# A change to a kernel

A Trainium2 kernel in raw Bass. Each change is traced through the code before it is run; then its result is given, and at the end why.

## The inputs

From the reference program:

~~~python
D_MODEL = 2048
BATCH = 1
SEQ = 256
DEPTH = 1
MIX_WIDTH = D_MODEL
RWKV_WIDTH = MIX_WIDTH // 2
RWKV_HEAD = 64
RWKV_HEADS = RWKV_WIDTH // RWKV_HEAD
DECAY_LORA = 64
AAA_LORA = 64
GATE_LORA = 160
RWKV_LN_EPS = 64e-5
ATT_WIDTH = MIX_WIDTH - RWKV_WIDTH
ATT_HEAD = 128
ATT_HEADS = ATT_WIDTH // ATT_HEAD
ATT_KV_HEADS = 2
IDX_HEADS = 16
IDX_HEAD = 64
TOPK_MAX = 256
Q_BLOCK = 128
ROPE_THETA = 500000.0
N_MEM = 256
CROSS_HEADS = 4
CROSS_HEAD = 128
D_FF = 4 * D_MODEL
NORM_EPS = 1e-5
RWKV_SPLITS = (RWKV_WIDTH, RWKV_WIDTH, RWKV_WIDTH, DECAY_LORA, AAA_LORA, GATE_LORA)
ATT_SPLITS = (ATT_WIDTH, ATT_KV_HEADS * ATT_HEAD, ATT_KV_HEADS * ATT_HEAD,
              IDX_HEADS * IDX_HEAD, IDX_HEAD, IDX_HEADS)
RWKV_COLS = sum(RWKV_SPLITS)
ATT_COLS = sum(ATT_SPLITS)
IN_COLS = RWKV_COLS + ATT_COLS
GRID_W = 64
CTX_LEN = 256
N_MIXERS = 3
N_MOD = 6
EPS = 1e-6
NEG_INF = -1e30
D_FF_2 = 5632
FFN_CONV = 3
CHUNK = 128
A_WIDTH = 2 * D_MODEL
A_GROUPS = 16
NA_HEADS = 16
def setup_inputs(seed=0):
    out = dict(first_inputs(seed))
    for name, value in second_inputs(seed + 1).items():
        if name != "x":
            out[name + "_2"] = value
    return out
def setup_inputs(seed=0):
    import zlib
    import numpy as np
    out = dict(_drawn_inputs(seed))
    spreads = {}
    factors = {'a0': 3.11,
     'k_k': 3.615,
     'lnx_w': 5.928,
     'lnx_b': 6.297,
     'norm_cross': 8.0,
     'norm_mem': 8.0,
     'norm_mlp': 7.546,
     'ffn_conv_b_2': 5.219}
    for name, (base, spread) in spreads.items():
        noise = np.random.default_rng([zlib.crc32(name.encode()), seed]).standard_normal(out[name].shape)
        drawn = base * np.exp(spread * noise) if base else spread * noise
        out[name] = jnp.asarray(drawn.astype(out[name].dtype))
    for name, factor in factors.items():
        out[name] = (out[name] * factor).astype(out[name].dtype)
    return out
~~~

## The kernel

This version passes the check below. Parts that the changes do not touch are left out, as marked.

~~~python
from contextlib import ExitStack
import numpy as np
import concourse.bass as bass
from concourse import mybir
F32 = mybir.dt.float32
F32R = mybir.dt.float32r
I32 = mybir.dt.int32
U8 = mybir.dt.uint8
ALU = mybir.AluOpType
ACT = mybir.ActivationFunctionType
AX_X = mybir.AxisListType.X
P = 128
# ... lines 13 to 17 left out
CH = 64
# ... lines 19 to 57 left out
    def wait(self, eng, g, i, name):
        eng.wait_ge(self.sems[g], len(self.names) * i + self.order(i).index(name) + 1)
# ... lines 60 to 64 left out
def make_mixers(nc, at, sem, A, K, e):
    proj, par, col, one, ps, ident, act_in = (e[x] for x in "proj par col one ps ident act_in".split())
    apart, preload = e["apart"], e["preload"]
    O1, O2, O3 = e["O_HI"], e["O_ACT"] + 16 * K, e["O_KV"]
    lanes = range(2)
# ... lines 70 to 72 left out
    OS = O2 + 11 * K + 640
# ... lines 74 to 77 left out
        return [at(f"{name}{q}", shape, first[q] if q < 2 else OR + 12 * K + 9 * K * (q - 2) + off) for q in range(4)]
    ar = sets("ar", [P, 2, T], 0, (OA, OA + 2 * K))
    bk = sets("bk", [P, 2, T], 2 * K, (OA + 4 * K, OA + 6 * K))
    gg = sets("gg", [P, T], 5 * K, (O3 + 5 * K + 512, OS))
    bo = sets("bo", [P, T], 6 * K, (OS + K, OS + 2 * K))
    e1 = sets("e1", [P, 4, CH + 1], 7 * K, (O3 + 6 * K + 512, OS + 3 * K))
    rk = sets("rk", [P, 8], 7 * K + 1088, (e["O_HL"] + 9 * K + 768, e["O_HL"] + 9 * K + 800))
    W = 9 * K
    OP = OR + 36 * K
    def temps(name, shape, early, early_stride, late, late_stride):
        first, rest = lane(name + "_", shape, early, early_stride), lane(name, shape, late, late_stride)
        return [first, rest, rest, rest]
    tb = temps("tb", [P, 2, T], OT0, 6 * K, OP, W)
    kk = temps("kk", [P, T], OT0 + 2 * K, 6 * K, OP + 2 * K, W)
    aa = temps("aa", [P, T], OT0 + 3 * K, 6 * K, OP + 3 * K, W)
    sg = temps("sg", [P, T], OT0 + 4 * K, 6 * K, OP + 4 * K, W)
    cs = temps("cs", [P, T], OT0 + 5 * K, 6 * K, OP + 5 * K, W)
    am = temps("am", [P, T], O2, 4 * K, OP + 6 * K, W)
    kq = temps("kq", [P, T], O2 + K, 4 * K, OP + 7 * K, W)
    bp = temps("bp", [P, T], O2 + 2 * K, 4 * K, OP + 8 * K, W)
    e2 = temps("e2", [P, T], O2 + 3 * K, 4 * K, OR + 34 * K, K)
    OC = OP + 18 * K
    tm = temps("tm", [P, 3, 2, P], OT0, 6 * K, OC, 3 * K)
    aw = temps("aw", [P, 2, 2, P], OT0 + 3 * K, 6 * K, OC + 6 * K, 2 * K)
    lm = lane("lm", [P, 2, 4, P], OC + 10 * K, 4 * K)
    xx = lane("xx", [P, 2, 4, CH], OC + 18 * K, 2 * K)
    pp = lane("pp", [P, 4, CH], OC + 22 * K, K)
    mt = lane("mt", [P, 2, CH], OC + 24 * K, K)
    st = lane("st", [P, 2, CH], OC + 24 * K + 512, K)
    pa = lane("pa", [P, 2, 2, P], O2, 2 * K)
    nn = lane("nn", [P, 3, CH], O2 + 4 * K, 768)
    r2 = lane("r2", [P, T], O2 + 5 * K + 512, K)
    y1 = lane("y1", [P, T], O2 + 7 * K + 512, K)
    yq = lane("yq", [P, T], O2 + 9 * K + 512, K)
    rv = lane("rv", [P, 8], O2 + 11 * K + 512, 32)
    mk = at("mk", [P, 9, P], O3)
    blk = at("blk", [P, 2, P], O3 + 4 * K + 512)
    m_tri = mk[:, 0:1, :].to_broadcast([P, 4, P])
    m_start = mk[:, 7:9, :].rearrange("p a b -> p (a b)")
    i64 = par[:, COL["i64"]:COL["i64"] + CH]
    omka = par[:, COL["spare"] + 16:COL["spare"] + 16 + RWT]
    OW = e["O_ACT"] + 16 * K
    tab = at("tab", [P, 4, T], OW)
    tp = at("tp", [P, 3, T], OW + 4 * K)
    posi = at("posi", [P, T], OW + 7 * K, I32)
    kd = at("kd", [P, 2, T], OW + 8 * K)
    rel = lane("rel", [P, 2, 384], OW + 10 * K, 3 * K)
    ki2 = at("ki2", [P, T], OA)
    sc = at("sc", [P, 384], OA + K)
    wk = at("wk", [P, 384], OA + 2 * K + 512)
    rt = lane("rt", [P, 2, T], OA + 4 * K, 2 * K)
    bias = at("bias", [P, 384], e["O_HL"] + 8 * K)
    wi = at("wi", [P, 2, 16], e["O_HL"] + 9 * K + 512)
    m8 = at("m8", [P, 2, 8], e["O_HL"] + 9 * K + 640)
    OT = O1 + 20 * K
    sm = [at(f"sm{j}", [P, 384], OT + 1536 * j) for j in range(8)]
    pt = [at(f"pt{j}", [P, 3, P], OT + 12 * K + 1536 * j) for j in range(2)]
    sx_ = at("sx_", [P, 8, 4], OT + 15 * K)
    def steps(name, names, later=None):
        return Steps([sem(f"{name}{g}") for g in lanes], names, later)
    PD = steps("prep_d", "km kv kk cs k2 bp bo at b0 bk rt", "km kv cs k2 bp kk bo at b0 bk rt")
    PA = steps("prep_a", "kq gg root sg aa am e1 e2 ta tb tc", "kq root sg aa gg am e1 e2 ta tb tc")
    PT = steps("prep_t", "kn wa g rb bs tr")
    CD = steps("core_d", "l0 l1 x0 t0 x1 z1 x2 z2 x3 z3 x4 z4 x5 r2 mt1 mt2 n0 n1 n2 s2 s3")
    CA = steps("core_a", "ey zw c1 c2 c3 c4 c5 ac y1")
    CT = steps("core_t", "ll ln w p1 q1 p2 q2 p3 q3 p4 q4 p5 q5 au ry mn s1 s2 yy")
    YD = steps("tail_d", "yd ve vi yn yo yg lo")
    YA = steps("tail_a", "yq vr hi")
    YT = steps("tail_t", "va vb")
    lw_in, lw2_in, mk_in, pos_in = sem("lw_in"), sem("lw2_in"), sem("mk_in"), sem("pos_in")
    swapped, kd_in, rt_zero = [sem(f"swapped{g}") for g in range(4)], sem("kd_in"), sem("rt_zero")
    SWAPPED = {}
    for g, names in enumerate((("r2", "q0", "q2", "k0"), ("r3", "q1", "q3"), ("r0",), ("r1",))):
        n = 0
        for name in names:
            n += 64 if name[0] == "r" else 32
            SWAPPED[name] = (g, n)
    pre_d, pre_a, tab_p = sem("pre_d"), sem("pre_a"), sem("tab_p")
    scored = lambda *js: "".join(f"a{j}{hd}{b} " for j in js for hd in range(2) for b in range(2))
    ID = Steps([sem("index_d")], "tb1 r0u r0t r0q r1u r1t r1q ki1 ki2 ki3 wi z r2u r2t r2q " + scored(0) + "r3u r3t r3q " +
               scored(1, 2) + "tb0 q0u q0t q0q " + scored(3) + "q1u q1t q1q " + scored(4, 5) + "q2u q2t q2q " + scored(6) +
               "q3u q3t q3q " + scored(7) + "k0u k0t k0q")
    IA = Steps([sem("index_a")], "s2 s3 s0 s1 rl0 rl1 rl2 rl3 rl4 rl5 rl6 rl7 vt")
    IT = Steps([sem("index_t")], "wt h0 h1 h2 h3 h4 h5 h6 h7 vt")
    JD = Steps([sem("sel_d")], "cp " + " ".join(f"m{r}{b} r{r}{b}" for r in range(8) for b in range(2)) + " eq bi")
    JP = Steps([sem("sel_p")], "c0 c1 d0 d1")
    softmax = lambda k: f"sm{k} ma{k} mb{k} ng{k} "
    HD = Steps([sem("att_d")], "".join(softmax(k) for k in range(4)) + "rc0 rc1 rc2 rc3 " + "".join(
        (softmax(k + 4) if k < 4 else "") + (f"rc{k + 3} " if 1 <= k < 5 else "") + f"lo{k} " for k in range(8)))
    HA = Steps([sem("att_a")], "".join(f"ea{k} eb{k} " for k in range(4)) + "pc0 pc1 h0 " + "".join(
        (f"ea{k + 2} eb{k + 2} " if k < 6 else "") + (f"pc{k} " if k < 8 else "") + f"h{k - 1} " for k in range(2, 9)))
    HT = Steps([sem("att_t")], "s0 s1 s2 s3 s4 s5 s6 s7 pt0 " + "".join((f"pt{k + 1} " if k < 7 else "") + f"o{k} " for k in range(8)))
    HP = Steps([sem("att_p")], " ".join(f"na{k} nb{k}" for k in range(8)))
    RWKV_ALL = len(YD.names) * 4
    def sync(sp):
        for g in lanes:
            sp.wait_ge(YD.sems[g], RWKV_ALL)
    def loads(act):
        act.dma_start(blk[:, :, :], A["const"][:, C_BLK1:C_BLK1 + 2, :]).then_inc(mk_in, 16)
        act.dma_start(mk[:, :, :], A["masks"]).then_inc(mk_in, 16)
    def late_loads(act):
        act.dma_start(lwa0[:, :, :, :], A["lora"][0:2].rearrange("n p b c -> p n b c")).then_inc(lw_in, 16)
    def lora_act(act):
        act.wait_ge(e["sh_done"], 3)
        act.activation(proj[0:64, T_LORA, 1:TW], proj[0:64, T_LORA, 1:TW], ACT.Tanh).then_inc(pre_a, 1)
        act.activation(proj[:, T_LORA + 1, 1:TW], proj[:, T_LORA + 1, 1:TW], ACT.Sigmoid).then_inc(pre_a, 1)
        act.activation(proj[0:32, T_LORA + 2, 1:TW], proj[0:32, T_LORA + 2, 1:TW], ACT.Sigmoid).then_inc(pre_a, 1)
    tiles = lambda n: (proj[:, T_R + n, 1:TW], proj[:, T_K + n, 1:TW], proj[:, T_V + n, 1:TW])
    chunks = lambda x: x.rearrange("p (c t) -> p c t", t=CH)
    swap = lambda x: x.rearrange("p (b c t) -> p c b t", b=2, c=2)
    by_head = lambda x: x.rearrange("p (b h f) -> p h b f", b=2, h=2)
    def swap_rows(eng, name, tile):
        g, half, starts = SWAPPED[name][0], 8 if name[0] == "r" else 16, (0, CH) if name[0] == "r" else (0,)
        for a in starts:
            for to, fr in ((a, a + half), (a + half, a)):
                eng.dma_start(rt[g % 2][to:to + half, :, :], proj[fr:fr + half, tile:tile + 2, 1:TW]).then_inc(swapped[g], 16)
    def early_swaps(sp, stream):
        stream(8, 16)
        loads(sp)
        sp.wait_ge(rt_zero, 3)
        sp.wait_ge(e["evac_done"], 8 + 4)
        for a in (0, CH):
            sp.dma_start(kd[a:a + CH, 0, :], proj[R_KI:R_KI + CH, T_KI, 1:TW]).then_inc(kd_in, 16)
            for to, fr in ((0, 8), (8, 0)):
                sp.dma_start(kd[a + to:a + to + 8, 1, :], proj[R_KI + fr:R_KI + fr + 8, T_KI, 1:TW]).then_inc(kd_in, 16)
        stream(16, 28)
# ... lines 204 to 206 left out
    def gpsimd(pool, sum_squares):
# ... lines 208 to 242 left out
        swap_halves("r2", T_QI + 4, "r0q")
# ... lines 244 to 253 left out
        for b, (src, pre) in enumerate(((sc, "c"), (bias, "d"))):
# ... lines 255 to 260 left out
        for k in range(8):
            HD.wait(pool, 0, 0, f"rc{k}")
            for b, name in enumerate("ab"):
# ... lines 264 to 302 left out
    def decays_a(act, i):
        for g in lanes:
            q = 2 * (i % 2) + g
            PD.wait(act, g, i, "cs")
            PA.done(act.activation(e1[q][:, :, 1:CH + 1], chunks(cs[i][g][:, :]), ACT.Exp, scale=-C_HALF), g, "e1")
# ... lines 308 to 322 left out
    def scalar(act, split_first):
# ... lines 324 to 339 left out
        def applied(i):
# ... lines 341 to 344 left out
            for g in lanes:
                CD.wait(act, g, i, "r2")
# ... lines 347 to 470 left out
    def index_vector(dve, n):
        def d(name, ins, chain=False):
# ... lines 473 to 493 left out
        if n == 30:
            IA.wait(dve, 0, 0, "s3")
# ... lines 496 to 511 left out
        for at_n, name, tile, table in ((38, "r2", T_QI + 4, 2), (40, "r3", T_QI + 6, 2), (46, "q0", T_Q, 0),
# ... lines 513 to 526 left out
        if n == 72:
            dve.wait_ge(mk_in, 32)
            dve.tensor_scalar(omka, col("k_a", 0, RWT), -1.0, 1.0, ALU.mult, ALU.add).then_inc(pre_d, 1)
            for q in range(2):
                ins = dve.memset(e1[q][:, :, 0:1], 1.0)
# ... lines 532 to 546 left out
        if n == 95:
            decayed_d(dve, 0); grown_d(dve, 0)
    def select(dve, n):
        def jd(name, ins, chain=False):
# ... lines 551 to 568 left out
    def index_tensor(pe, g, s):
# ... lines 570 to 623 left out
        if (g, s) == (9, 3):
            pe.wait_ge(mk_in, 32)
            pe.wait_ge(lw_in, 16)
            evacuated(9)
            norm_k_t(pe, 0)
            lora_t(pe, 0)
            gate_t(pe, 0)
        if (g, s) == (10, 0):
            for z in lanes:
                PD.wait(pe, z, 0, "km")
                PA.wait(pe, z, 0, "aa")
        if (g, s) == (10, 3):
            evacuated(10)
            spread_k_t(pe, 0)
        if (g, s) == (11, 0):
            for z in lanes:
                PD.wait(pe, z, 0, "kk")
        if (g, s) == (11, 2):
            evacuated(11)
            bonus_t(pe, 0)
        if (g, s) == (11, 7):
            turn_t(pe, 0)
    def pd(dve, i, g, name, ins, chain=False):
        PD.done(ins, g, name)
        if chain:
            PD.wait(dve, g, i, name)
    def norm_k_d(dve, i):
        for g in lanes:
            PT.wait(dve, g, i, "kn")
            if i == 0:
                PA.wait(dve, g, i, "gg")
            pd(dve, i, g, "km", dve.tensor_scalar(rk[2 * (i % 2) + g][:, 0:4], sums_of(i, g), 1e-24, None, ALU.max))
    def inverse_k_d(dve, i):
        for g in lanes:
            q = 2 * (i % 2) + g
            PA.wait(dve, g, i, "root")
            pd(dve, i, g, "kv", dve.reciprocal(rk[q][:, 4:8], rk[q][:, 0:4]))
    def key_d(dve, i):
        for g in lanes:
            n = 2 * i + g
            PT.wait(dve, g, i, "rb")
            pd(dve, i, g, "kk", dve.scalar_tensor_tensor(kk[i][g][:, :], tiles(n)[1], col("k_k", n), bank(i, g, "rb")[:, 0:T],
                                                    ALU.mult, ALU.mult))
    def decay_sum_d(dve, i):
        for g in lanes:
            PA.wait(dve, g, i, "sg")
            pd(dve, i, g, "cs", dve.tensor_tensor_scan(cs[i][g][:, :], m_start, sg[i][g][:, :], 0.0, ALU.mult, ALU.add))
    def bonus_d(dve, i):
        for g in lanes:
            n = 2 * i + g
            PA.wait(dve, g, i, "am")
            pd(dve, i, g, "k2", dve.tensor_tensor(tb[i][g][:, 1, :], tiles(n)[1], am[i][g][:, :], ALU.mult), True)
            pd(dve, i, g, "bp", dve.scalar_tensor_tensor(bp[i][g][:, :], tiles(n)[0], col("r_k", n), tb[i][g][:, 1, :],
                                                    ALU.mult, ALU.mult))
    def bonus_v_d(dve, i):
        for g in lanes:
            PT.wait(dve, g, i, "bs")
            pd(dve, i, g, "bo", dve.tensor_tensor(bo[2 * (i % 2) + g][:, :], bank(i, g, "bs")[:, 0:T], tiles(2 * i + g)[2], ALU.mult))
    def decayed_d(dve, i, which=lanes):
        for g in which:
            q = 2 * (i % 2) + g
            PA.wait(dve, g, i, "e2")
            for c in range(2):
                ins = dve.scalar_tensor_tensor(chunks(ar[q][:, 0, :])[:, 1 - c:4:2, :], chunks(kk[i][g][:, :])[:, c:4:2, :], -1.0,
                                               e1[q][:, c:4:2, 0:CH], ALU.mult, ALU.mult)
            pd(dve, i, g, "at", ins)
            pd(dve, i, g, "b0", dve.tensor_tensor(tb[i][g][:, 0, :], kk[i][g][:, :], aa[i][g][:, :], ALU.mult))
    def grown_d(dve, i, which=lanes):
        for g in which:
            q = 2 * (i % 2) + g
            PD.wait(dve, g, i, "b0")
            pd(dve, i, g, "bk", dve.tensor_tensor(bk[q][:, :, :], tb[i][g][:, :, :], e2[i][g][:, :].unsqueeze(1).to_broadcast([P, 2, T]),
                                             ALU.mult))
            pd(dve, i, g, "rt", dve.tensor_tensor(chunks(ar[q][:, 1, :]), chunks(tiles(2 * i + g)[0]), e1[q][:, :, 1:CH + 1],
                                             ALU.mult))
    def vector(dve, split_first):
        for q in (2, 3):
            ins = dve.memset(e1[q][:, :, 0:1], 1.0)
        ins.then_inc(pre_d, 1)
        dve.wait_ge(pre_d, 3)
        tri = lambda x: x.rearrange("p (a b) -> p a b", a=4)
        def cd(i, g, name, ins, chain=False):
            CD.done(ins, g, name)
            if chain:
                CD.wait(dve, g, i, name)
        level = lambda lv, w: half_of(mk[:, lv + 1, w * CH:(w + 1) * CH].bitcast(I32), lv, w).unsqueeze(1)
        def masked(i, g):
            CT.wait(dve, g, i, "ll")
            for hd in range(2):
                cd(i, g, f"l{hd}", dve.tensor_tensor(lm[g][:, hd, :, :], tri(ps[:, 4 * g + 2 + hd, :]), m_tri, ALU.mult))
        def first(i):
            for g in lanes:
                CA.wait(dve, g, i, "ey")
                CT.wait(dve, g, i, "ln")
                for w, name in enumerate(("x0", "t0")):
                    cd(i, g, name, dve.copy_predicated(xx[g][:, w, :, w:CH:2].rearrange("p (h b) c -> p h b c", h=2),
                                                       mk[:, 1, w * CH + w:(w + 1) * CH:2].bitcast(I32).unsqueeze(1).unsqueeze(1)
                                                       .to_broadcast([P, 2, 2, CH // 2]),
                                                       ps[:, 4 * g:4 * g + 2, w * P:w * P + CH].rearrange("p h (b c) -> p h b c", b=2)))
        def doubled(i, lv):
            for w in range(2) if lv < 5 else (1,):
                for g in lanes:
                    if w == 0 or lv == 5:
                        CT.wait(dve, g, i, f"q{lv}")
                    cd(i, g, f"z{lv}" if w and lv < 5 else f"x{lv}", dve.copy_predicated(
                        half(xx[g][:, w, :, :], lv, w), level(lv, w).to_broadcast([P, 4, CH >> (lv + 1), 1 << lv]),
                        packed(ps[:, 4 * g + 1, 0:P] if w else ps[:, 4 * g, T:T + P], lv)))
        def state(i):
            for g in lanes:
                q = 2 * (i % 2) + g
                CT.wait(dve, g, i, "ry")
                cd(i, g, "r2", dve.tensor_tensor(swap(r2[g][:, :]), ps[:, 4 * g + 1:4 * g + 3, 0:P]
                                                 .rearrange("p c (b t) -> p c b t", b=2), swap(ar[q][:, 1, :]), ALU.add))
            for g in lanes:
                q = 2 * (i % 2) + g
                CT.wait(dve, g, i, "mn")
                b3, b0 = ps[:, 4 * g + 3, :], ps[:, 4 * g, :]
                cd(i, g, "mt1", dve.tensor_tensor(mt[g][:, 0, :], b0[:, 0:CH], i64, ALU.add))
                cd(i, g, "mt2", dve.tensor_tensor(mt[g][:, 1, :], b3[:, 0:CH], i64, ALU.add))
                for c, v in enumerate((b3[:, CH:2 * CH], b0[:, CH:2 * CH], b3[:, 2 * CH:3 * CH])):
                    cd(i, g, f"n{c}", dve.tensor_scalar(nn[g][:, c, :], v, e1[q][:, c, CH:CH + 1], None, ALU.mult), c == 2)
            for c in (1, 2):
                if i < 3:
                    (decayed_d, grown_d)[c - 1](dve, i + 1, (1,))
                for g in lanes:
                    q = 2 * (i % 2) + g
                    CT.wait(dve, g, i, f"s{c}")
                    cd(i, g, f"s{c + 1}", dve.scalar_tensor_tensor(
                        st[g][:, c - 1, :], ps[:, 4 * g + 1, CH * (c - 1):CH * c], e1[q][:, c, CH:CH + 1],
                        nn[g][:, c, :], ALU.mult, ALU.add))
        def yd_(i, g, name, ins, chain=False):
            YD.done(ins, g, name)
            if chain:
                YD.wait(dve, g, i, name)
        def outputs(i):
            for g in lanes:
                CT.wait(dve, g, i, "yy")
                CA.wait(dve, g, i, "y1")
                yd_(i, g, "yd", dve.tensor_tensor(y1[g][:, CH:T], ps[:, 4 * g, CH:T], y1[g][:, CH:T], ALU.add))
        def variance(i):
            for g in lanes:
                YT.wait(dve, g, i, "va")
                yd_(i, g, "ve", dve.tensor_scalar(rv[g][:, 0:4], ps[:, 4 * g, T:T + 4], 1.0 / CH, EPS_HEAD, ALU.mult, ALU.add))
        def inverse(i):
            for g in lanes:
                YA.wait(dve, g, i, "vr")
                yd_(i, g, "vi", dve.reciprocal(rv[g][:, 4:8], rv[g][:, 0:4]))
        def normed(i):
            for g in lanes:
                n, q = 2 * i + g, 2 * (i % 2) + g
                y = y1[g][:, :]
                YT.wait(dve, g, i, "vb")
                yd_(i, g, "yn", dve.scalar_tensor_tensor(y, y, col("lnx_w", n), spread_bank(i, g), ALU.mult, ALU.mult), True)
                yd_(i, g, "yo", dve.scalar_tensor_tensor(y, y, col("lnx_b", n), bo[q][:, :], ALU.add, ALU.add), True)
                yd_(i, g, "yg", dve.tensor_tensor(yq[g][:, :], y, gg[q][:, :], ALU.mult))
        def low_part(i):
            for g in lanes:
                n = 2 * i + g
                YA.wait(dve, g, i, "hi")
                yd_(i, g, "lo", dve.tensor_tensor(act_in[:, n, T:2 * T], yq[g][:, :], act_in[:, n, 0:T].bitcast(F32),
                                                  ALU.subtract))
        def hd_(name, ins, chain=False):
            HD.done(ins, 0, name)
            if chain:
                HD.wait(dve, 0, 0, name)
        def maxima(k):
            HT.wait(dve, 0, 0, f"s{k}")
            hd_(f"sm{k}", dve.scalar_tensor_tensor(sm[k][:, :], ps[:, (2, 6, 3, 7)[k % 4], 0:384], ATT_SCALE, bias[:, :],
                                                   ALU.mult, ALU.add), True)
            hd_(f"ma{k}", dve.tensor_reduce(sx_[:, k, 0:1], sm[k][:, 0:P], AX_X, ALU.max))
            hd_(f"mb{k}", dve.tensor_reduce(sx_[:, k, 1:2], sm[k][:, P:384], AX_X, ALU.max), True)
            hd_(f"ng{k}", dve.tensor_scalar(sx_[:, k, 0:2], sx_[:, k, 0:2], -1.0, None, ALU.mult))
        def reciprocal(k):
            HA.wait(dve, 0, 0, f"eb{k}")
            hd_(f"rc{k}", dve.reciprocal(sx_[:, k, 2:4], sx_[:, k, 2:4]))
        for g in lanes:
            masked(0, g)
            dve.memset(pp[g][:, :, :], 0.0).then_inc(pre_d, 1)
        first(0)
        for i in range(4):
            more = i < 3
            if more:
                norm_k_d(dve, i + 1)
            doubled(i, 1)
            if i:
                low_part(i - 1)
            if more:
                inverse_k_d(dve, i + 1)
                decay_sum_d(dve, i + 1)
            else:
                JP.wait(dve, 0, 0, "d1")
                maxima(0)
# ... lines 816 to 831 left out
            if more:
                decayed_d(dve, i + 1, (0,))
                grown_d(dve, i + 1, (0,))
# ... lines 835 to 860 left out
    rows = lambda c: slice(CH * c, CH * c + CH)
    def norm_k_t(pe, i):
        for g in lanes:
            PA.wait(pe, g, i, "kq")
            if i:
                CA.wait(pe, g, i - 1, "zw")
            for b in range(2):
                ins = pe.matmul(sums_of(i, g)[:, 2 * b:2 * b + 2], kq[i][g][:, b * P:(b + 1) * P], blk[:, 0, 0:P:CH],
                         start=True, stop=True)
            PT.done(ins, g, "kn")
    def lora_t(pe, i):
        for g in lanes:
            if i > 1:
                YD.wait(pe, g, i - 2, "yn")
        for g in lanes:
            n, o = 2 * i + g, slice(g * T, (g + 1) * T)
            for k in range(2):
                r = rows(k)
                ins = pe.matmul(bank(i, k, "wa")[:, o], lwa(n, k)[r, :], lora_in(0)[r, :], start=True, stop=True)
            PT.done(ins, g, "wa")
    def gate_t(pe, i):
        for g in lanes:
            n = 2 * i + g
            if i:
                PD.wait(pe, g, i, "km")
            pe.matmul(bank(i, g, "g")[:, T:2 * T], lwa(n, 2), lora_in(1), start=True, stop=False)
            PT.done(pe.matmul(bank(i, g, "g")[:, T:2 * T], lwa(n, 3), lora_in(2), start=False, stop=True), g, "g")
    def spread(pe, out, x):
        for b in range(2):
            for hd in range(2):
                ins = pe.matmul(out[rows(hd), b * P:(b + 1) * P], x[:, 2 * b + hd:2 * b + hd + 1].to_broadcast([P, CH]), ident[:, :],
                         start=True, stop=True)
        return ins
    def spread_k_t(pe, i):
        for g in lanes:
            PD.wait(pe, g, i, "kv")
            if i:
                PA.wait(pe, g, i, "gg")
            PT.done(spread(pe, bank(i, g, "rb")[:, 0:T], rk[2 * (i % 2) + g][:, 4:8]), g, "rb")
    def bonus_t(pe, i):
        for g in lanes:
            PD.wait(pe, g, i, "bp")
            for z in lanes:
                PA.wait(pe, z, i, "aa")
            PT.done(pe.matmul(bank(i, g, "bs")[:, 0:T], blk[:, 0, :], bp[i][g][:, :], start=True, stop=True), g, "bs")
    def turn_t(pe, i, which=lanes):
        for g in which:
            q = 2 * (i % 2) + g
            if i:
                CA.wait(pe, g, i - 1, "y1")
                CD.wait(pe, g, i - 1, "n2")
            PD.wait(pe, g, i, "rt")
            for w, x in enumerate((ar[q], bk[q])):
                for b in range(2):
                    pe.transpose(bank(i, g, "tr")[:, (2 * w + b) * P:(2 * w + b + 1) * P], x[:, 0, b * P:(b + 1) * P],
                                 ident[:, :])
            for b in range(2):
                pe.transpose(bank(i, g, "tv")[:, b * P:(b + 1) * P], bk[q][:, 1, b * P:(b + 1) * P], ident[:, :])
                ins = pe.matmul(bank(i, g, "tv")[:, T + b * P:T + (b + 1) * P],
                                tiles(2 * i + g)[2][:, b * P:(b + 1) * P], blk[:, 1, :], start=True, stop=True)
            PT.done(ins, g, "tr")
    def tensor(pe):
        mm = pe.matmul
        HC = CH // 2
        four = [(hd, b) for hd in range(2) for b in range(2)]
        quads = [(w, b, hd, cc) for w in range(2) for b in range(2) for hd in range(2) for cc in range(2)]
        def unused(bank, n):
            for _ in range(n):
                mm(ps[:, bank, 384:512], blk[:, 0, :], blk[:, 0, :], start=True, stop=True)
        def chunk_products(i):
            for g in lanes:
                q = 2 * (i % 2) + g
                PA.wait(pe, g, i, "tc")
                if i == 0:
                    PA.wait(pe, 1, i, "tc")
                if i == 0 and g:
                    unused(0, 5)
                    pe.wait_ge(e["evac_done"], e["p_done"])
                av = ar[q].rearrange("p a (c t) -> p (a c) t", t=CH)
                for w, b, hd, cc in quads:
                    c = 2 * b + cc
                    o = (2 * w + b) * P
                    ins = mm(ps[rows(cc), 4 * g + 2 + hd, o:o + P], bk[q][rows(hd), w, CH * c:CH * c + CH],
                             av[rows(hd), c ^ 1:5 + c:4 + c - (c ^ 1), :], start=True, stop=True)
                CT.done(ins, g, "ll")
        def first(i):
            for g in lanes:
                q = 2 * (i % 2) + g
                if i:
                    YD.wait(pe, g, i - 1, "ve")
                elif g:
                    unused(5, 9)
                av = ar[q].rearrange("p a (c t) -> p (a c) t", t=CH)
                for turned, b, hd, cc in quads:
                    c = 2 * b + cc
                    o = P * turned + CH // 2 * b
                    n_, t_ = av[rows(hd), c ^ 1, :], bk[q][rows(hd), 0, CH * c:CH * c + CH]
                    ins = mm(ps[rows(cc ^ turned), 4 * g + hd, o:o + CH // 2], t_ if turned else n_,
                             n_[:, 1:CH:2] if turned else t_[:, 0:CH:2], start=True, stop=True)
                CT.done(ins, g, "ln")
        def applied_v(i):
            for g in lanes:
                if i == 0 and g:
                    unused(3, 6)
                CD.wait(pe, g, i, "l1")
                for u, (hd, b) in enumerate(four):
                    for cc in range(2):
                        ins = mm(ps[rows(1 - cc), 4 * g + 2, u * CH:(u + 1) * CH], lm[g][rows(cc), hd, 2 + b, 0:CH],
                                 tm[i][g][rows(cc), 2, b, CH * hd:CH * hd + CH], start=True, stop=True)
                CT.done(ins, g, "w")
        def product(i, lv):
            for g in lanes:
                CD.wait(pe, g, i, "t0" if lv == 1 else f"x{lv - 1}")
                for u, (hd, b) in enumerate(four):
                    for cc in range(2):
                        ins = mm(ps[rows(1 - cc), 4 * g, u * HC:(u + 1) * HC], lm[g][rows(cc), hd, b, 0:CH],
                                 half_of(xx[g][rows(cc), 0, u, :], lv, 0), start=True, stop=True)
                CT.done(ins, g, f"p{lv}")
        def doubled(i, lv):
            for g in lanes:
                CA.wait(pe, g, i, f"c{lv}")
                if lv > 1:
                    CD.wait(pe, g, i, f"z{lv - 1}")
                for u in range(4):
                    for cc in range(2):
                        k, f = rows(cc), rows(1 - cc)
                        if lv < 5:
                            mm(ps[k, 4 * g, T + u * HC:T + (u + 1) * HC], xx[g][f, 1, u, :], half_of(pp[g][f, u, :], lv, 0),
                               start=True, stop=True)
                        ins = mm(ps[f, 4 * g + 1, u * HC:(u + 1) * HC], pp[g][f, u, :], half_of(xx[g][f, 1, u, :], lv, 1),
                                 start=True, stop=True)
                CT.done(ins, g, f"q{lv}")
        def applied(i):
            for g in lanes:
                CD.wait(pe, g, i, "x5")
                CA.wait(pe, g, i, "zw")
                for u, (hd, b) in enumerate(four):
                    for cc in range(2):
                        f = rows(1 - cc)
                        ins = mm(ps[rows(cc), 4 * g, u * P:(u + 1) * P], xx[g][f, 1, u, :], aw[i][g][f, hd, b, :], start=True, stop=True)
                CT.done(ins, g, "au")
            for g in lanes:
                CA.wait(pe, g, i, "ac")
                if i < 3:
                    PD.wait(pe, g, i + 1, "bo")
                else:
                    HD.wait(pe, 0, 0, f"sm{2 + g}")
                for b in range(2):
                    o, y = slice(b * CH, b * CH + CH), slice(P + b * CH, P + b * CH + CH)
                    for step in range(3):
                        for hd in range(2):
                            for cc in range(2):
                                k, f, n = rows(cc), rows(hd), 4 * g + 1 + cc
                                if step == 0:
                                    mm(ps[f, n, o], pa[g][k, hd, b, 0:CH], lm[g][k, hd, b, CH:P], start=True, stop=True)
                                elif step == 1:
                                    mm(ps[f, n, y], pa[g][k, hd, b, CH:P], lm[g][k, hd, b, CH:P], start=True, stop=False)
                                else:
                                    ins = mm(ps[f, n, y], tm[i][g][k, 2, b, CH * hd:CH * hd + CH], lm[g][k, hd, 2 + b, CH:P],
                                             start=False, stop=True)
                CT.done(ins, g, "ry")
            for g in lanes:
                for step, c, hd in [(0, 1, 0), (0, 2, 0), (0, 1, 1), (0, 2, 1)] + [
                        (step, c, hd) for cs_ in ((0, 1), (2,)) for step in (1, 2) for hd in range(2) for c in cs_]:
                    o, b, f = rows(c % 2), c // 2, rows(hd)
                    bank, n_at = 4 * g + (0 if c == 1 else 3), (1, 1, 2)[c] * CH
                    if step == 0:
                        mm(ps[f, bank, 0:CH], pa[g][o, hd, b, 0:CH], tm[i][g][o, 0, b, f], start=True, stop=True)
                    elif step == 1:
                        mm(ps[f, bank, n_at:n_at + CH], tm[i][g][o, 0, b, f], pa[g][o, hd, b, CH:P], start=True, stop=False)
                    else:
                        ins = mm(ps[f, bank, n_at:n_at + CH], tm[i][g][o, 1, b, f], tm[i][g][o, 2, b, f], start=False, stop=True)
                CT.done(ins, g, "mn")
            for c in (1, 2):
                if c == 2 and i < 3:
                    turn_t(pe, i + 1, (0,))
                for g in lanes:
                    CD.wait(pe, g, i, "n2" if c == 1 else "s2")
                    if c == 1:
                        CA.wait(pe, g, i, "y1")
                    for hd in range(2):
                        f = rows(hd)
                        s = nn[g][f, 0, :] if c == 1 else st[g][f, 0, :]
                        ins = mm(ps[f, 4 * g + 1, CH * (c - 1):CH * c], mt[g][f, c - 1, :], s, start=True, stop=True)
                    CT.done(ins, g, f"s{c}")
            for g in lanes:
                CD.wait(pe, g, i, "s3")
                for hd in range(2):
                    f = rows(hd)
                    for c in range(1, 4):
                        s = nn[g][f, 0, :] if c == 1 else st[g][f, c - 2, :]
                        ins = mm(ps[f, 4 * g, CH * c:CH * c + CH], s, r2[g][f, CH * c:CH * c + CH], start=True, stop=True)
                CT.done(ins, g, "yy")
        def variance(i):
            for g in lanes:
                YA.wait(pe, g, i, "yq")
                for b in range(2):
                    ins = mm(ps[:, 4 * g, T + 2 * b:T + 2 * b + 2], yq[g][:, b * P:(b + 1) * P], blk[:, 0, 0:P:CH],
                             start=True, stop=True)
                YT.done(ins, g, "va")
        def inverse(i):
            for g in lanes:
                YD.wait(pe, g, i, "vi")
                YT.done(spread(pe, spread_bank(i, g), rv[g][:, 4:8]), g, "vb")
        def scores(k):
            if k < 2:
                CA.wait(pe, k, 3, "zw")
            elif k < 4:
                YD.wait(pe, k - 2, 2, "yn")
            else:
                CA.wait(pe, k % 2, 3, "y1")
                CD.wait(pe, k % 2, 3, "n2")
            for b in range(2):
                ins = mm(ps[:, (2, 6, 3, 7)[k % 4], b * P:b * P + P * (b + 1)], proj[:, T_Q + k, 1 + b * P:1 + (b + 1) * P],
                         proj[:, T_KA + k // 4, 1:1 + P * (b + 1)], start=True, stop=True)
            HT.done(ins, 0, f"s{k}")
        def turned_p(k):
            HP.wait(pe, 0, 0, f"nb{k}")
            if k >= 2:
                HA.wait(pe, 0, 0, f"pc{k - 2}")
            else:
                YD.wait(pe, k, 3, "yn")
            for b in range(3):
                ins = pe.transpose(ps[:, 4 * (k % 2) + 1, b * P:(b + 1) * P], sm[k][:, b * P:(b + 1) * P], ident[:, :])
            HT.done(ins, 0, f"pt{k}")
        chunk_products(0)
        first(0)
        for i in range(4):
            more = i < 3
            applied_v(i)
            if i:
                inverse(i - 1)
            product(i, 1)
            if more:
                norm_k_t(pe, i + 1)
                if i == 0:
                    pe.wait_ge(lw_in, 32)
                if i == 1:
                    pe.wait_ge(lw2_in, 16)
                lora_t(pe, i + 1)
            doubled(i, 1)
# ... lines 1102 to 1149 left out
def schedule(loop, iters, lens, split, evac, primed=0, ahead=None, aside=None, tail_first=False, early=None, first=None, firsts=3):
    S, R = sum(lens), RING + 1
    due, end = {}, 0
    for g, ln in enumerate(lens):
# ... lines 1154 to 1195 left out
def staged(t, *stages):
    for s, f in enumerate(stages):
# ... lines 1198 to 1204 left out
class Lin:
    def __init__(self, n0, g0, lens, iters):
        self.n0, self.g0, self.lens, self.iters, self.S = n0, g0, lens, iters, sum(lens)
        self.ends = [sum(lens[:k + 1]) for k in range(len(lens))]
        assert n0 % RING == 0 and self.S % RING == 0 and (iters == 1 or len(lens) % 2 == 0)
    def slot(self, i, p):
        return self.n0 + i * self.S + p
# ... lines 1212 to 1217 left out
def build(nc, A, out):
# ... lines 1219 to 1227 left out
    def at(name, shape, off, dt=F32, end=None):
# ... lines 1229 to 1291 left out
    ps = ctx.enter_context(nc.psum_tensor("ps", [P, 8, 512], F32))
# ... lines 1293 to 1326 left out
    nf_in, fg_in, hn_done, sqt_done, scaled_a, scaled_d, turned = sems("nf_in fg_in hn_done sqt_done scaled_a scaled_d turned")
# ... lines 1328 to 1332 left out
    NORM = {nm: k for k, nm in enumerate(["mix", "mem", "cross", "mlp", "final", "g0", "g1", "out"])}
# ... lines 1334 to 1337 left out
    XP = {nm: 16 * k for k, nm in enumerate(["mix", "mem", "cross", "mlp", "g0", "g1"])}
    HS = {"mix_out": (0, "cross"), "a_uo": (16, "g1"), "ffn": (32, "out"), "ffn_tail": (48, "out")}
# ... lines 1340 to 1389 left out
    XT = Steps([x_t], "s0 s1 s2 s3 pt0 pt1 pt2 pt3 o0 o1 o2 o3")
# ... lines 1391 to 1524 left out
    def _(sp):
# ... lines 1526 to 1537 left out
        def stream(n0, n1):
            with sp.Fori(0, (n1 - n0) // 4) as q:
                for r in range(4):
                    load(n0 + 4 * q + r, r)
        first = L["mix_out"].n0
# ... lines 1543 to 1561 left out
        def stream_with_ada(n0, m0, count):
            with sp.Fori(0, (count - 4) // 4) as q:
                for r in range(8):
                    if r % 2 == 0:
                        load_ada(m0 + 4 * q + r // 2, r // 2)
                    load(n0 + 4 + 8 * q + r, r % 4)
            for r in range(4):
                load_ada(m0 + count - 4 + r, r)
                load(n0 + 2 * count - 4 + r, r)
        mlp, a_v, uo = L["mlp"], L["a_v"], L["a_uo"]
        stream(first + 4, mlp.n0 + 4)
        stream_with_ada(mlp.n0, 0, ADA_MLP)
        stream(a_v.n0, a_v.n0 + 4)
        stream_with_ada(a_v.n0, ADA_MLP, ADA_V)
        stream(uo.n0, uo.n0 + 68)
        sp.wait_ge(mixed, 16)
        stream_with_ada(uo.n0 + 64, ADA_MLP + ADA_V, ADA_V)
        stream(L["ffn"].n0, NSLOT)
        for k, (b, c, n, e) in enumerate(OUT):
# ... lines 1581 to 1584 left out
    def _(pool):
# ... lines 1586 to 1588 left out
        def sum_squares(nm):
            n0 = SQ[nm][0]
# ... lines 1591 to 1594 left out
            for m in range(n0, SQ[nm][1] - (4 if nm == "mlp" else 0)):
                q = m - n0
# ... lines 1597 to 1623 left out
    def _(act):
        loop = looped(act)
        def split(lin):
            def f(i, p):
                r = p % RING
                act.wait_ge(w_landed[r], 16 * (lin.n0 // 4 + i * (lin.S // 4) + p // 4 + 1))
# ... lines 1630 to 1636 left out
        def squares(src, dst, n0, chunks=range(DC)):
            for j in chunks:
                if j >= 4:
                    act.wait_ge(ss_done, n0 + j - 3)
# ... lines 1641 to 1646 left out
        def prepare(nm, shift=None, chunks=range(DC), ahead=None):
            dst, x = xn, sqm if nm == "mem" else tt
            for j in chunks:
# ... lines 1650 to 1758 left out
        def cross_norm(i, p):
            if p == CROSS_AT:
                norm("cross")
            if 5 <= p <= 8:
                act.wait_ge(slot_used, L["k"].n0 + RING)
# ... lines 1764 to 1907 left out
    def _(dve):
# ... lines 1909 to 1929 left out
        def sum_two_slots_on(n0):
            def f(i, p):
                if p % 2 and p < 67 and (p, n0 + 32 * i) not in ((65, 96), (65, ADA_MLP + 32)):
                    if p == 5:
                        sum_ada(n0 + 32 * i)
                    sum_ada(n0 + 32 * i + (p - 3) // 2)
# ... lines 1936 to 1978 left out
        def prepare(nm, src, gain, shift=None, chunks=range(DC), ahead=None, at_once=False):
# ... lines 1980 to 1985 left out
            for j in chunks:
# ... lines 1987 to 2005 left out
        def turned_prepare(nm, gain, shift, ahead):
# ... lines 2007 to 2009 left out
            for j in range(DC):
                for k in PIECE_AT.get(j, ()):
                    scale_piece(nm, k)
                dve.wait_ge(turned, TN[nm] + j + 1)
# ... lines 2014 to 2034 left out
        def base_sums(nm):
            of = HS[nm][1] if nm != "mlp" else "final"
            n, eps, k = (2, EPS_1, 0) if of == "final" else (1, EPS_2, 3 if of == "g1" else 5)
            dve.wait_ge(sqt_done, SQT[of] - (4 if of == "final" else 2))
# ... lines 2039 to 2243 left out
        def beside(i, p):
            for k, (g, s) in enumerate(MIX_AT):
# ... lines 2246 to 2295 left out
    def _(pe):
# ... lines 2297 to 2393 left out
        def turn(nm, js):
            for j in js:
                if j < DC:
# ... lines 2397 to 2402 left out
                    ins.then_inc(turned, 1)
# ... lines 2404 to 2413 left out
        def stat(nm, after=None, parts=("ss", 12, 13, 14, 15)):
# ... lines 2415 to 2443 left out
        def warm(n, bank=stat_bank["mix"] + 2):
# ... lines 2445 to 2563 left out
def _slots(w, groups):
    rows = w.shape[0]
    outs = []
    for cols in groups:
# ... lines 2568 to 2570 left out
        outs.append(g.reshape(rows // 256, 2, P, 512).transpose(0, 2, 1, 3).reshape(rows // 256, P, SLOT))
# ... lines 2572 to 2575 left out
def _arrays(x):
# ... lines 2577 to 2620 left out
    for q, (width, half) in enumerate(((128, 16), (64, 8))):
# ... lines 2622 to 2629 left out
    same = i[:, None] // CH == i[None, :] // CH
# ... lines 2631 to 2634 left out
    for hd in range(2):
# ... lines 2636 to 2641 left out
    s_, t_ = i[:, None] % CH, np.arange(CH)[None, :]
    masks[:, 0, 0:CH], masks[:, 0, CH:P] = s_ < t_, s_ <= t_
    for lv in range(6):
        b = 2 ** lv
        same_2b = s_ // (2 * b) == t_ // (2 * b)
        masks[:, 1 + lv, 0:CH] = same_2b & (s_ // b % 2 == 1) & (t_ // b % 2 == 0)
        masks[:, 1 + lv, CH:P] = same_2b & (t_ // b % 2 == 1) & (s_ // b % 2 == 0)
    masks[:, 7:9] = (np.arange(T) % CH != 0).reshape(2, P)
    lora = np.zeros((RWT, P, 4, P), np.float32)
    tiles = lambda w: w.reshape(w.shape[0], RWT, P).transpose(1, 0, 2)
# ... lines 2652 to 2674 left out
~~~

## The check

Each version is built for the chip and then run in the instruction-level simulator with its race detector on. The run must end, and the outputs must be finite and agree with the reference within bounds. A version can fail by a data race, a semaphore race, a deadlock, NaN or inf, wrong values, a read of memory that it has not written, or a refusal by the build. The simulator fills memory that was never written with NaN and refuses most reads of bytes that still belong to an earlier tile. The race detector takes semaphore waits and drains, with what follows from them, as order. Queue order serves between TensorE's matmuls and transposes, except in the row-tile case below; on another engine it does not order a compute instruction's write after an earlier compute instruction's read, whatever the distance. It also counts as data races, when nothing orders them, two engines on one PSUM bank and 32-partition quadrant, reads included; two matmuls from different row tiles of one tiling mode into one bank and quadrant; and two Pool instructions in which different Q7 cores both read or both write the same 16 partitions, the cores being counted from each operand's start partition. A wait on an engine's compute instruction covers its earlier compute instructions. Most reads of SBUF or PSUM bytes last written under another tensor's name are refused, padding included.

## Change 1, to the kernel above

~~~diff
--- before.py
+++ after.py
@@ -683,9 +683,9 @@
         for g in which:
             q = 2 * (i % 2) + g
             PA.wait(dve, g, i, "e2")
-            for c in range(2):
-                ins = dve.scalar_tensor_tensor(chunks(ar[q][:, 0, :])[:, 1 - c:4:2, :], chunks(kk[i][g][:, :])[:, c:4:2, :], -1.0,
-                                               e1[q][:, c:4:2, 0:CH], ALU.mult, ALU.mult)
+            for to, of, n in ((0, 1, 1), (1, 0, 1), (2, 2, 2)):
+                ins = dve.scalar_tensor_tensor(chunks(ar[q][:, 0, :])[:, to:to + n, :], chunks(kk[i][g][:, :])[:, of:of + n, :], -1.0,
+                                               e1[q][:, of:of + n, 0:CH], ALU.mult, ALU.mult)
             pd(dve, i, g, "at", ins)
             pd(dve, i, g, "b0", dve.tensor_tensor(tb[i][g][:, 0, :], kk[i][g][:, :], aa[i][g][:, :], ALU.mult))
     def grown_d(dve, i, which=lanes):
@@ -922,6 +922,8 @@
     def tensor(pe):
         mm = pe.matmul
         HC = CH // 2
+        place = lambda b, cc: (2 * b + cc) if b else 1 - cc
+        far = lambda b, cc: rows(cc if b else 1 - cc)
         four = [(hd, b) for hd in range(2) for b in range(2)]
         quads = [(w, b, hd, cc) for w in range(2) for b in range(2) for hd in range(2) for cc in range(2)]
         def unused(bank, n):
@@ -940,8 +942,9 @@
                 for w, b, hd, cc in quads:
                     c = 2 * b + cc
                     o = (2 * w + b) * P
+                    n = place(b, cc)
                     ins = mm(ps[rows(cc), 4 * g + 2 + hd, o:o + P], bk[q][rows(hd), w, CH * c:CH * c + CH],
-                             av[rows(hd), c ^ 1:5 + c:4 + c - (c ^ 1), :], start=True, stop=True)
+                             av[rows(hd), n:5 + c:4 + c - n, :], start=True, stop=True)
                 CT.done(ins, g, "ll")
         def first(i):
             for g in lanes:
@@ -954,8 +957,8 @@
                 for turned, b, hd, cc in quads:
                     c = 2 * b + cc
                     o = P * turned + CH // 2 * b
-                    n_, t_ = av[rows(hd), c ^ 1, :], bk[q][rows(hd), 0, CH * c:CH * c + CH]
-                    ins = mm(ps[rows(cc ^ turned), 4 * g + hd, o:o + CH // 2], t_ if turned else n_,
+                    n_, t_ = av[rows(hd), place(b, cc), :], bk[q][rows(hd), 0, CH * c:CH * c + CH]
+                    ins = mm(ps[far(b, cc) if turned else rows(cc), 4 * g + hd, o:o + CH // 2], t_ if turned else n_,
                              n_[:, 1:CH:2] if turned else t_[:, 0:CH:2], start=True, stop=True)
                 CT.done(ins, g, "ln")
         def applied_v(i):
@@ -965,7 +968,7 @@
                 CD.wait(pe, g, i, "l1")
                 for u, (hd, b) in enumerate(four):
                     for cc in range(2):
-                        ins = mm(ps[rows(1 - cc), 4 * g + 2, u * CH:(u + 1) * CH], lm[g][rows(cc), hd, 2 + b, 0:CH],
+                        ins = mm(ps[far(b, cc), 4 * g + 2, u * CH:(u + 1) * CH], lm[g][rows(cc), hd, 2 + b, 0:CH],
                                  tm[i][g][rows(cc), 2, b, CH * hd:CH * hd + CH], start=True, stop=True)
                 CT.done(ins, g, "w")
         def product(i, lv):
@@ -973,7 +976,7 @@
                 CD.wait(pe, g, i, "t0" if lv == 1 else f"x{lv - 1}")
                 for u, (hd, b) in enumerate(four):
                     for cc in range(2):
-                        ins = mm(ps[rows(1 - cc), 4 * g, u * HC:(u + 1) * HC], lm[g][rows(cc), hd, b, 0:CH],
+                        ins = mm(ps[far(b, cc), 4 * g, u * HC:(u + 1) * HC], lm[g][rows(cc), hd, b, 0:CH],
                                  half_of(xx[g][rows(cc), 0, u, :], lv, 0), start=True, stop=True)
                 CT.done(ins, g, f"p{lv}")
         def doubled(i, lv):
@@ -981,9 +984,9 @@
                 CA.wait(pe, g, i, f"c{lv}")
                 if lv > 1:
                     CD.wait(pe, g, i, f"z{lv - 1}")
-                for u in range(4):
+                for u, (hd, b) in enumerate(four):
                     for cc in range(2):
-                        k, f = rows(cc), rows(1 - cc)
+                        k, f = rows(cc), far(b, cc)
                         if lv < 5:
                             mm(ps[k, 4 * g, T + u * HC:T + (u + 1) * HC], xx[g][f, 1, u, :], half_of(pp[g][f, u, :], lv, 0),
                                start=True, stop=True)
@@ -996,7 +999,7 @@
                 CA.wait(pe, g, i, "zw")
                 for u, (hd, b) in enumerate(four):
                     for cc in range(2):
-                        f = rows(1 - cc)
+                        f = far(b, cc)
                         ins = mm(ps[rows(cc), 4 * g, u * P:(u + 1) * P], xx[g][f, 1, u, :], aw[i][g][f, hd, b, :], start=True, stop=True)
                 CT.done(ins, g, "au")
             for g in lanes:
~~~

### Trace

**Step 1. Hunks, in order.**
- `decayed_d`: two stepped Vector instructions become three over `((0, 1, 1), (1, 0, 1), (2, 2, 2))`. It touches `ar[q][:, 0, :]`, `kk`, `e1`, and the step `at`.
- `tensor`: new helpers `place` and `far`.
- `chunk_products`: the slice start `c ^ 1` becomes `n`. Banks 4g+2+hd.
- `first`: the index of `av` and the output rows when `turned`. Banks 4g+hd.
- `applied_v`: output rows become `far(b, cc)`. Bank 4g+2.
- `product`: output rows become `far(b, cc)`. Bank 4g.
- `doubled`: `f` becomes `far(b, cc)`. Banks 4g and 4g+1.
- `applied`: `f` becomes `far(b, cc)` in the "au" loop. Bank 4g.

**Step 2. The helpers.** `place(0, 0)` = 1, `place(0, 1)` = 0, `place(1, 0)` = 2, `place(1, 1)` = 3. Formerly `c ^ 1` gave 1, 0, 3, 2, so only the b = 1 pair changes. `far(0, cc)` is `rows(1 - cc)` and `far(1, cc)` is `rows(cc)`. For b = 1 the far half is now the same half as the near one.

**Step 3. `decayed_d`.** Does it store what `place` expects? Trip 1: slot 0 gets chunk 1, shape [P, 1, 64]. Trip 2: slot 1 gets chunk 0. Trip 3: slots 2:4 get chunks 2:4, shape [P, 2, 64]. The factor `e1[q][:, of:of + n, 0:CH]` takes the same chunks. All four slots are written once and the map equals `place`. The scalar is still the immediate -1.0, and all operands remain fp32 in SBUF over 128 partitions. `pd(..., "at", ins)` increments once, on the third instruction, and a wait on it covers the earlier two. Semaphore totals do not move.

**Step 4. `chunk_products` slices.** `av` has eight slots, four of `at` and four of `rt`. The slice is `n:5+c:4+c-n`.
- c = 0: 1:5:3 gives 1, 4.
- c = 1: 0:6:5 gives 0, 5.
- c = 2: 2:7:4 gives 2, 6.
- c = 3: 3:8:4 gives 3, 7.

Each is chunk c of `at` followed by chunk c of `rt`, in bounds. As for tiles, the operands lie on `rows(hd)` and the bank is 4g+2+hd, so one bank sees only one row tile, whichever `rows(cc)` is written. This place holds.

**Step 5. `first`.** The operands lie on `rows(hd)` and the bank is 4g+hd, so again there is one row tile per bank. With turned = 1 and b = 0 the outputs go to rows 64-127 for cc = 0 and 0-63 for cc = 1. With b = 1 they go to 0-63 and 64-127. Each (b, half) pair still receives one product at columns `P * turned + 32 * b`, so the Vector copy over all 128 partitions finds every element written. Its mask uses `s_ = i % CH`, the same in both halves, so moving a block between halves needs no other mask.

**Step 6. `applied_v`, i = 0, g = 0.** The matmul reads `lm[g][rows(cc), hd, 2 + b, 0:CH]` and `tm[i][g][rows(cc), 2, b, ...]`, so K = 64 starting at 64*cc: the row tile is cc. Its output is 64 partitions of bank 2. The first trips are:
- u = 0 (hd 0, b 0), cc 0: row tile 0 to partitions 64-127, columns 0-63.
- u = 0, cc 1: row tile 64 to partitions 0-63, columns 0-63.
- u = 1 (hd 0, b 1), cc 0: row tile 0 to partitions 0-63, columns 64-127.
- u = 1, cc 1: row tile 64 to partitions 64-127, columns 64-127.

Formerly `rows(1 - cc)` tied each half of the bank to one row tile. Now the second and third matmuls come from different row tiles in the same 64x64 mode, and both enter bank 2, quadrants 0 and 1. The second and fourth share a row tile; the first and fourth differ and meet in quadrants 2 and 3.

**Step 7. Does anything order them?** Between u = 0 and u = 1 the loop holds only matmuls. `CD.wait(pe, g, i, "l1")` stands before the loop, and `CT.done(ins, g, "w")` comes after it. Columns are disjoint, but the Trainium skill's PSUM page says that two TensorE writes from different row tiles into one bank and quadrant collide, with software responsible for the ordering. Measured results are an error at four or more fp32 columns, and these have 64. The check's queue order between TensorE instructions also stops at row tiles. The question stays open and becomes a fault.

**Step 8. Is the old code free of such pairs nearby?** In the "ry" loop the operand half is `rows(cc)` and the bank is 4g+1+cc. In the "mn" loop the bank is 0 for c = 1 (rows 64-127) and 3 for c = 0, 2 (rows 0-63). Each bank there has one row tile. The printed passing code separates row tiles by bank or by output half, and the new mapping breaks the second kind.

**Step 9. The remaining places.**
- `product`: operands on `rows(cc)`, output `far(b, cc)` in bank 4g. The same crossing, 32 columns wide.
- `doubled`, first matmul: operands on `f`, output `rows(cc)` in bank 4g. Half 0 is written from row tile 64 for b = 0 and row tile 0 for b = 1: crossing again. Second matmul: operands and output both on `f` in bank 4g+1, so there is none.
- "au": operands on `f`, output `rows(cc)` in bank 4g. Crossing.

**Step 10. Values and waits.** `at` for b = 1 now sits in its own half, so its transposes by `turn_t` land on `rows(cc)`, matching `far` in `aw`, `xx` and `pp`. The ScalarE copies into `aw`, `pp` and `pa` are in lines left out, so that is not closed. No wait or increment name changed, so no deadlock is visible in the printed lines.

**Step 11. Weighing.** Numerically the relabelling looks consistent, and the build gets legal slices. The first fault met is in `applied_v(0)`: neighbouring matmuls of different row tiles into bank 2 on one half, on every schedule, before any wrong value could reach an output. The forecast is a data race of the PSUM bank kind.

Verdict before the run: it fails with a data race (chance of passing: 4 in 100).

### Result

The version failed with a data race.

~~~text
PsumBankConflict: PSUM bank conflict (core 0): PE WRITE(ps) and the earlier PE WRITE(ps) both use PSUM bank 2, partitions 0-31, and nothing orders them: the earlier instruction is PE instruction #1684 and engine PE is only synchronized with PE instructions through #1620. PSUM collision: two Tensor Engine matmuls from different row tiles (stationary operands at SBUF partitions 64 and 0, tiling mode 64x64) write the same PSUM bank quadrant (partitions 0-63 and 0-63) without ordering. The PE array runs different row tiles of one tiling mode concurrently; on trn2 this is NRT error 1004 (PSUM_COLLISION) at 4 or more fp32 columns per matmul and silently wrong sums at 1-2 columns.
Prior Instruction I-14386 :  PE Matmult out=[dt.float32@ps_set+1024:[[4096, 64], [1, 64]]] in=[dt.float32@tm_0_162_set+49664:[[768, 64], [1, 64]], dt.float32@lm0_170_set+65792:[[1024, 64], [1, 64]]] start_tensor_calc=True stop_tensor_calc=True tile_size=(64, 64) tile_position=(64, 0) 
Current Instruction I-14387 :  PE Matmult out=[dt.float32@ps_set+1088:[[4096, 64], [1, 64]]] in=[dt.float32@tm_0_162_set+640:[[768, 64], [1, 64]], dt.float32@lm0_170_set+384:[[1024, 64], [1, 64]]] start_tensor_calc=True stop_tensor_calc=True tile_size=(64, 64) tile_position=(0, 0) 
~~~

## Trying a fix

Steps 6 and 7 found it: #1684 is the `u = 0`, `cc = 1` matmul (tile position 64), and I-14387 the `u = 1`, `cc = 0` one, both into bank 2. Order between the two `b` groups is needed here and in step 9's `product`, `doubled` and "au".

~~~diff
--- before.py
+++ after.py
@@ -141,5 +141,5 @@
     CD = steps("core_d", "l0 l1 x0 t0 x1 z1 x2 z2 x3 z3 x4 z4 x5 r2 mt1 mt2 n0 n1 n2 s2 s3")
     CA = steps("core_a", "ey zw c1 c2 c3 c4 c5 ac y1")
-    CT = steps("core_t", "ll ln w p1 q1 p2 q2 p3 q3 p4 q4 p5 q5 au ry mn s1 s2 yy")
+    CT = steps("core_t", "ll ln wh w ph1 p1 qh1 q1 ph2 p2 qh2 q2 ph3 p3 qh3 q3 ph4 p4 qh4 q4 ph5 p5 q5 ah au ry mn s1 s2 yy")
     YD = steps("tail_d", "yd ve vi yn yo yg lo")
     YA = steps("tail_a", "yq vr hi")
@@ -925,4 +925,8 @@
         place = lambda b, cc: (2 * b + cc) if b else 1 - cc
         far = lambda b, cc: rows(cc if b else 1 - cc)
+        by_pair = [(2 * hd + b, hd, b) for b in range(2) for hd in range(2)]
+        def parted(i, g, name, ins):
+            CT.done(ins, g, name)
+            CT.wait(pe, g, i, name)
         four = [(hd, b) for hd in range(2) for b in range(2)]
         quads = [(w, b, hd, cc) for w in range(2) for b in range(2) for hd in range(2) for cc in range(2)]
@@ -967,16 +971,20 @@
                     unused(3, 6)
                 CD.wait(pe, g, i, "l1")
-                for u, (hd, b) in enumerate(four):
+                for u, hd, b in by_pair:
                     for cc in range(2):
                         ins = mm(ps[far(b, cc), 4 * g + 2, u * CH:(u + 1) * CH], lm[g][rows(cc), hd, 2 + b, 0:CH],
                                  tm[i][g][rows(cc), 2, b, CH * hd:CH * hd + CH], start=True, stop=True)
+                    if u == 2:
+                        parted(i, g, "wh", ins)
                 CT.done(ins, g, "w")
         def product(i, lv):
             for g in lanes:
                 CD.wait(pe, g, i, "t0" if lv == 1 else f"x{lv - 1}")
-                for u, (hd, b) in enumerate(four):
+                for u, hd, b in by_pair:
                     for cc in range(2):
                         ins = mm(ps[far(b, cc), 4 * g, u * HC:(u + 1) * HC], lm[g][rows(cc), hd, b, 0:CH],
                                  half_of(xx[g][rows(cc), 0, u, :], lv, 0), start=True, stop=True)
+                    if u == 2:
+                        parted(i, g, f"ph{lv}", ins)
                 CT.done(ins, g, f"p{lv}")
         def doubled(i, lv):
@@ -985,5 +993,5 @@
                 if lv > 1:
                     CD.wait(pe, g, i, f"z{lv - 1}")
-                for u, (hd, b) in enumerate(four):
+                for u, hd, b in by_pair:
                     for cc in range(2):
                         k, f = rows(cc), far(b, cc)
@@ -993,4 +1001,6 @@
                         ins = mm(ps[f, 4 * g + 1, u * HC:(u + 1) * HC], pp[g][f, u, :], half_of(xx[g][f, 1, u, :], lv, 1),
                                  start=True, stop=True)
+                    if u == 2 and lv < 5:
+                        parted(i, g, f"qh{lv}", ins)
                 CT.done(ins, g, f"q{lv}")
         def applied(i):
@@ -998,8 +1008,10 @@
                 CD.wait(pe, g, i, "x5")
                 CA.wait(pe, g, i, "zw")
-                for u, (hd, b) in enumerate(four):
+                for u, hd, b in by_pair:
                     for cc in range(2):
                         f = far(b, cc)
                         ins = mm(ps[rows(cc), 4 * g, u * P:(u + 1) * P], xx[g][f, 1, u, :], aw[i][g][f, hd, b, :], start=True, stop=True)
+                    if u == 2:
+                        parted(i, g, "ah", ins)
                 CT.done(ins, g, "au")
             for g in lanes:
~~~

Within one `b`, each half of a bank has one row tile; the wait on the last `b = 0` matmul orders everything before `b = 1`. Eleven names lengthen `CT`, in the order of issue, and waits by name follow. Left-out lines that count `CT` by hand, or `ScalarE` copies that assume crossed halves for `b = 1`, could still fail it. Neither seems likely, so a pass is expected. Chance of passing: 82 in 100.

The patched version passed the check.

The pass confirms that order between the two `b` groups closes the fault and that the relabelled values agree with the reference; the patched version was not run on a chip. The patch cures the fault and keeps the whole new mapping. It gives up overlap between the groups, and below level 5 also holds `doubled`'s second matmuls of `b = 1`, which did not cross. The waits in `product`, `doubled` and "au" were not tested alone.

## Why change 1 failed

The deciding rule is in the message and in the Trainium skill's PSUM page: matmuls from different row tiles of one tiling mode may not write one bank and quadrant unordered. Before the change, `rows(1 - cc)` protected these lines by giving each half of the bank one row tile.

The hazard is real on a chip: each matmul writes 64 fp32 columns, and the page reports error 1004 from four columns up.

The trace in hindsight. Steps 6 and 7 decided it and hold: the first named the reported pair, the second the missing order. Step 9 named the same crossing in `product`, the first matmul of `doubled`, and "au". The printed indices support all three, though the failing run reached none of them; the patched version puts a wait in each. Step 10 left the values open because the ScalarE copies into `aw`, `pp` and `pa` are not printed. The patched version keeps the relabelling and passed, so its values agree with the reference.

To carry over. When a change remaps which partitions a partial-array matmul reads or writes, list for each PSUM bank and quadrant the row tile given by the operands' start partition. Two different row tiles of one tiling mode there need an order between them, even at disjoint columns.
